# A change to a kernel

A Trainium2 kernel in Tile for eight cores. Each change is traced through the code before it is run; then its result is given, and at the end why.

## The inputs

From the reference program:

~~~python
D_MODEL = 1024
BATCH = 1
SEQ = 1024
DEPTH = 1
MIX_WIDTH = D_MODEL
HG_WIDTH = MIX_WIDTH // 2
HG_HEAD_DIM = 128
HG_HEADS = HG_WIDTH // HG_HEAD_DIM
GL_WIDTH = MIX_WIDTH - HG_WIDTH
GL_HEADS = 4
GL_DV = GL_WIDTH // GL_HEADS
GL_DK = GL_DV // 2
GL_QK = GL_HEADS * GL_DK
GATE_RANK = 16
GATE_TAU = 16.0
CHUNK = 16
N_GROUPS = 8
EXPERTS_PER_GROUP = 8
N_EXPERTS = N_GROUPS * EXPERTS_PER_GROUP
TOP_K = 2
D_EXPERT = D_MODEL // 2
MOE_BLOCK = 128
DEEPNORM_ALPHA = (2.0 * DEPTH) ** 0.25
DEEPNORM_BETA = (8.0 * DEPTH) ** -0.25
LN_EPS = 1e-5
IN_SPLITS = (HG_WIDTH, HG_WIDTH, HG_WIDTH, HG_WIDTH, GL_QK, GL_QK, GL_WIDTH, GATE_RANK, GL_WIDTH)
IN_COLS = sum(IN_SPLITS)
kernel_name = 'hymba_hgrn2_gla_hmoe_deepnorm'
_drawn_inputs = setup_float32
def setup_float32(seed: int = 0) -> dict:
    key = jax.random.key(0)
    ks = jax.random.split(key, 20)
    L = DEPTH
    f32 = jnp.float32
    def nrm(k, shape, scale):
        return jax.random.normal(k, shape, f32) * scale
    col_scale = jnp.concatenate([jnp.full((n,), DEEPNORM_BETA if i in (2, 6) else 1.0, f32)
                                 for i, n in enumerate(IN_SPLITS)])
    return {
        'x': nrm(ks[0], (BATCH, SEQ, D_MODEL), 1.0),
        'w_in': nrm(ks[1], (L, D_MODEL, IN_COLS), D_MODEL ** -0.5) * col_scale,
        'w_a2': nrm(ks[2], (L, GATE_RANK, GL_QK), GATE_RANK ** -0.5),
        'b_a': nrm(ks[3], (L, GL_QK), 0.1),
        'lb_logits': nrm(ks[4], (L + 1, HG_WIDTH), 0.5),
        'norm_h': 1.0 + nrm(ks[5], (L, HG_WIDTH), 0.02),
        'norm_g': 1.0 + nrm(ks[6], (L, GL_WIDTH), 0.02),
        'w_out': nrm(ks[7], (L, MIX_WIDTH, D_MODEL), MIX_WIDTH ** -0.5 * DEEPNORM_BETA),
        'ln1_g': 1.0 + nrm(ks[8], (L, D_MODEL), 0.02),
        'ln1_b': nrm(ks[9], (L, D_MODEL), 0.02),
        'w_group_router': nrm(ks[10], (L, D_MODEL, N_GROUPS), D_MODEL ** -0.5),
        'w_expert_router': nrm(ks[11], (L, D_MODEL, N_EXPERTS), D_MODEL ** -0.5),
        'w_gate': nrm(ks[12], (L, N_EXPERTS, D_MODEL, D_EXPERT), D_MODEL ** -0.5 * DEEPNORM_BETA),
        'w_up': nrm(ks[13], (L, N_EXPERTS, D_MODEL, D_EXPERT), D_MODEL ** -0.5 * DEEPNORM_BETA),
        'w_down': nrm(ks[14], (L, N_EXPERTS, D_EXPERT, D_MODEL), D_EXPERT ** -0.5 * DEEPNORM_BETA),
        'ln2_g': 1.0 + nrm(ks[15], (L, D_MODEL), 0.02),
        'ln2_b': nrm(ks[16], (L, D_MODEL), 0.02),
    }
def setup_float32(seed=0):
    import zlib
    import numpy as np
    out = dict(_drawn_inputs(seed))
    spreads = {}
    factors = {'w_a2': 2.684,
     'b_a': 6.441,
     'norm_h': 8.0,
     'norm_g': 8.0,
     'ln1_g': 2.947,
     'ln1_b': 2.803,
     'ln2_g': 2.863,
     'ln2_b': 2.858}
    for name, (base, spread) in spreads.items():
        noise = np.random.default_rng([zlib.crc32(name.encode()), seed]).standard_normal(out[name].shape)
        drawn = base * np.exp(spread * noise) if base else spread * noise
        out[name] = __import__('jax').numpy.asarray(drawn.astype(out[name].dtype))
    for name, factor in factors.items():
        out[name] = (out[name] * factor).astype(out[name].dtype)
    return out
def setup_inputs():
    return {k: jnp.asarray(v).astype(jnp.bfloat16) for k, v in setup_float32(0).items()}
~~~

## The kernel

This version passes the check below. Parts that the changes do not touch are left out, as marked.

~~~python
import numpy as np
import concourse.bass as bass
from concourse import mybir
from concourse.replica_groups import get_dma_mask_from_physical, logical_to_physical_core_id
from concourse.libnrt import PhysicalAddress
AXES = ("core_a", "core_b", "hbm")
NC = 8
T, D = 1024, 1024
CE = 64
NB = 2
CAP = 16 * NB
ALPHA = 2.0 ** 0.25
EPS = 1e-5
NMETA = 16
ROW = D + NMETA
BF = mybir.dt.bfloat16
# ... lines 17 to 22 left out
AX = mybir.AxisListType
GROUPS = [list(range(NC))]
# ... lines 25 to 30 left out
def _const_table():
    cols = {}
    parts = []
    def add(name, a):
# ... lines 35 to 41 left out
    add("io8", np.tile(np.arange(8), (128, 1)))
    add("io32m", np.tile(np.arange(CAP) - 256, (128, 1)))
    add("ioCm", np.tile(np.arange(CE) - 256, (128, 1)))
    add("gsub", np.tile(np.repeat(np.arange(8), 8), (128, 1)))
    return np.concatenate(parts, 1).astype(np.float32), cols
def _core_table():
    t = np.zeros((NC, 128, 8), np.float32)
    for c in range(NC):
        hg = c < 4
        t[c, :, 0] = 1.0 if hg else 0.0
        if hg:
            t[c, :, 2] = 128 ** -0.5
        else:
            t[c, :64, 1] = 1.0
            t[c, :64, 2] = 64 ** -0.5
# ... lines 57 to 62 stand in the diff
    ctab, cc = _const_table()
    consts = nc.inline_tensor(ctab.astype(mybir.dt.np(BF)), name="consts_bf")
    cores = nc.inline_tensor(_core_table(), name="core_scalars")
    sp = nc.sync
    V, A, G, PE = nc.vector, nc.scalar, nc.gpsimd, nc.tensor
    x2 = ins["x"][0]
    w_in = ins["w_in"][0]
    from contextlib import ExitStack
    with ExitStack() as es:
        kp = es.enter_context(tc.sbuf_pool(name="keep", bufs=1))
        wp = es.enter_context(tc.sbuf_pool(name="wts", bufs=1))
# ... lines 74 to 78 left out
        def core_col(i):
            return core[:, i:i + 1]
        xa = wp.tile([128, 8, 1024], BF, name="xa", tag="xa")
        w4 = wp.tile([128, 8, 512], BF, name="w4", tag="w4")
        wga = kp.tile([128, 8, 16], BF, name="wga")
        xr = x2.rearrange("(b p) d -> p b d", p=128)
        sp.dma_start(out=ct[:], in_=consts[:, :])
        sp.dma_start(out=xa[:, 0:2, :], in_=xr[:, 0:2, :])
        pid = nc.sync.partition_id()
# ... lines 88 to 96 left out
        sp.dma_start(out=w4[:, :, 128:256], in_=wr(off_f, 128))
        sp.dma_start(out=xa[:, 2:4, :], in_=xr[:, 2:4, :])
        sp.dma_start(out=wga[:], in_=w_in[:, 3072:3088].rearrange("(k p) c -> p k c", p=128))
        pid_sp = off(pid * 1, 0, 7)
        sp.dma_start(out=core[:], in_=cores[bass.ds(pid_sp, 1), :, :].rearrange("o p c -> (o p) c"))
        sp.dma_start(out=w4[:, :, 0:128], in_=wr(off_q, 128))
        sp.dma_start(out=xa[:, 4:6, :], in_=xr[:, 4:6, :])
# ... lines 104 to 107 left out
        sp.dma_start(out=a2r[64:80, :], in_=ins["w_a2"][0, :, bass.ds(off_a, 64)])
        bar = kp.tile([128, 1], BF, name="bar")
        V.memset(bar[:], 0.0)
        sp.dma_start(out=bar[0:64, :], in_=ins["b_a"][0, bass.ds(off_a, 64)].rearrange("(p o) -> p o", o=1))
        lbr = kp.tile([128, 2], BF, name="lbr")
        sp.dma_start(out=lbr[:], in_=ins["lb_logits"][:, bass.ds(off_h, 128)].rearrange("l p -> p l"))
        sp.dma_start(out=xa[:, 6:8, :], in_=xr[:, 6:8, :])
        off_v = off(1024 + h4 * 128 + g * 1536, 0, 3088)
        off_g = off(1536 + h4 * 128 + g * 1552, 0, 3472)
        sp.dma_start(out=w4[:, :, 256:384], in_=wr(off_v, 128))
        sp.dma_start(out=w4[:, :, 384:512], in_=wr(off_g, 128))
        gnr = kp.tile([128, 2], BF, name="gnr")
        sp.dma_start(out=gnr[:, 0:1], in_=ins["norm_h"][0, bass.ds(off_h, 128)].rearrange("(p o) -> p o", o=1))
        sp.dma_start(out=gnr[:, 1:2], in_=ins["norm_g"][0, bass.ds(off_h, 128)].rearrange("(p o) -> p o", o=1))
        off_t = off(pid * 128, 0, 896)
        wrg = kp.tile([128, 8, 8], BF, name="wrg")
        wre = kp.tile([128, 8, 64], BF, name="wre")
# ... lines 125 to 131 stand in the diff
            i = sp.dma_start(out=out, in_=in_)
            if len(chain) >= 4:
                tc.add_manual_dep(i.ins, chain[-4].ins.name,
# ... lines 135 to 143 stand in the diff
                    wdma(wgu[:, j, k:k + 2], ins[n][0, e].rearrange("(p k) f -> p k f", p=128)[:, k:k + 2])
            for k in range(4):
                wdma(wd[:, k], ins["w_down"][0, e, k * 128:(k + 1) * 128, :])
            wts.append((wgu, wd))
        load_expert(0)
        sp.dma_start(out=xm[:], in_=x2[bass.ds(off_t, 128), :])
        sp.dma_start(out=wrg[:], in_=ins["w_group_router"][0].rearrange("(p k) c -> p k c", p=128))
        sp.dma_start(out=wre[:], in_=ins["w_expert_router"][0].rearrange("(p k) c -> p k c", p=128))
        for i, n in enumerate(("ln1_g", "ln1_b")):
            sp.dma_start(out=lnp[:, i, :], in_=ins[n][0, :].rearrange("(p k) -> p k", p=128))
        for i, n in enumerate(("ln1_g", "ln1_b", "ln2_g", "ln2_b")):
            sp.dma_start(out=lnr[i:i + 1, :], in_=ins[n][:, :])
        onesb = kp.tile([128, 128], BF, name="onesb")
# ... lines 157 to 163 stand in the diff
        onesf = kp.tile([128, 128], F32, name="onesf")
        G.memset(onesf[:], 1.0 / D)
        identb, trib = C("ident"), C("tri")
        identf = kp.tile([128, 128], F32, name="identf")
        G.tensor_copy(identf[:], identb)
        warm = kp.tile([128, 1], F32, name="warm")
        A.preload_act_table_set("natural_log_exp_and_others")
        caus = kp.tile([128, 128], U8, name="caus")
        G.tensor_copy(caus[:], C("causal"))
        glam = kp.tile([128, 8, 16], U8, name="glam")
        V.tensor_copy(glam[:], core_col(4).unsqueeze(2).to_broadcast([128, 8, 16]))
        a2 = kp.tile([128, 128], BF, name="a2")
        V.memset(a2[:], 0.0)
# ... lines 177 to 183 stand in the diff
        V.tensor_scalar(lbd[:, 1:2], lbd[:, 1:2], 1.0, None, ALU.add)
# ... lines 185 to 192 stand in the diff
        xT = wp.tile([128, 8, 1024], BF, name="xT", tag="xT")
        with tc.sbuf_pool(name="mix", bufs=1) as mp, tc.psum_pool(name="psA", bufs=1) as pA:
            def H4(name, tag=None, bufs=1, shape=(128, 512), dt=F32):
                return mp.tile(list(shape), dt, name=name, tag=tag or name, bufs=bufs)
            def H2(name, tag=None, bufs=1, shape=(128, 4, 128)):
                return mp.tile(list(shape), BF, name=name, tag=tag or name, bufs=bufs)
            bm = H2("bm")
# ... lines 200 to 207 stand in the diff
                p = pj(name)
                for k in range(8):
                    PE.matmul(p[:], lhsT=w4[:, k, lo:lo + 128], rhs=xT[:, k, ts], start=(k == 0), stop=(k == 7))
                return p
            st = [dict() for _ in range(2)]
            def transposes(h):
                for b in range(4 * h, 4 * h + 4):
                    pt = pA.tile([128, 8, 128], BF, name="pt", tag="pt", bufs=2)
# ... lines 216 to 218 left out
            def qk(h):
# ... lines 220 to 231 left out
                A.activation(s["kpv"][:], p1[:], ACT.Identity, scale=core_col(1), bias=Bhg)
                z = H4("z", bufs=2)
                V.scalar_tensor_tensor(z[:], p1[:], core_col(0), p2s[:], ALU.mult, ALU.add)
                s["z"] = z
            def qproj(h):
                s = st[h]
                pq = proj(0, slice(h * 512, h * 512 + 512), "pq")
                s["q"] = H4("q", bufs=2)
                A.activation(s["q"][:], pq[:], ACT.Identity, scale=core_col(2))
# ... lines 241 to 266 stand in the diff
                    b = 4 * h + n
                    for k in range(8):
                        PE.matmul(pv[:, n, :], lhsT=xT[:, k, b * 128:(b + 1) * 128], rhs=w4[:, k, 256:384], start=(k == 0), stop=(k == 7))
# ... lines 270 to 275 stand in the diff
                ge = H4("ge")
                A.activation(ge[:], gc[:], ACT.Exp, scale=-1.0)
                A.activation(ge[:], ge[:], ACT.Ln, bias=1.0)
# ... lines 279 to 356 stand in the diff
                pss = pA.tile([128, 512], F32, name="pss", tag="pm", bufs=3)
                PE.matmul(pss[:], lhsT=onesb[:], rhs=sq[:], start=True, stop=True)
                og = H4("og")
                V.tensor_tensor(og[:], pof, s["gT"][:], ALU.mult)
                rr = H4("rr")
                A.activation(rr[:], pss[:], ACT.Ln, scale=1.0 / 128, bias=eps[:])
                A.activation(rr[:], rr[:], ACT.Exp, scale=-0.5)
                V.scalar_tensor_tensor(oT[:, 4 * h:4 * h + 4, :].rearrange("p n c -> p (n c)"), og[:], gain[:, 1:2], rr[:], ALU.mult, ALU.mult)
            transposes(0)
            qk(0)
            transposes(1)
# ... lines 368 to 375 stand in the diff
            wrb = mp.tile([128, 8, 72], F32, name="wrb")
            lnpf = kp.tile([128, 2, 8], F32, name="lnpf")
            G.tensor_copy(lnpf[:], lnp[:])
            G.tensor_tensor(wrf[:, :, 0:8], wrg[:], lnpf[:, 0, :].unsqueeze(2).to_broadcast([128, 8, 8]), ALU.mult)
# ... lines 380 to 391 stand in the diff
                A.copy(wcm[:], pcs[:, 0, :])
                G.tensor_tensor(wrf[:], wrf[:], wcm[:].unsqueeze(1).to_broadcast([128, 8, 72]), ALU.subtract)
                idh = kp.tile([128, 2, 128], BF, name="idh")
                a_hi = 1.1875
# ... lines 396 to 408 stand in the diff
        sp.dma_start(out=wout[:], in_=ins["w_out"][0].rearrange("(k p) d -> p k d", p=128))
        load_expert(3)
        rp = es.enter_context(tc.sbuf_pool(name="post", bufs=1))
        load_expert(4, rp)
        def table_after(name, inst):
            p = A.preload_act_table_set(name)
# ... lines 415 to 421 stand in the diff
            inc = co.remote_dma_broadcast_einops(orx[:], oT[:], remote_sem=co.sems[0], rearrange="R P S F -> S P R F")
            co.wait_inc(co.sems[0], inc, acquire=[orx[:]])
        T_ = lambda name, shape, dt=F32, **k: rp.tile(list(shape), dt, name=name, **k)
        def ln_stats(src, pfx):
            sx = T_(pfx + "st", (128, 2, 6))
            for i in range(2):
                V.bn_stats(sx[:, i, :], src(i))
            mv = T_(pfx + "mv", (128, 2))
            V.bn_aggr(mv[:], sx[:].rearrange("p a b -> p (a b)"))
            rs = T_(pfx + "rs", (128, 1))
            A.activation(rs[:], mv[:, 1:2], ACT.Ln, bias=eps[:])
            A.activation(rs[:], rs[:], ACT.Exp, scale=-0.5)
            return mv, rs
        zz = T_("zz", (128, 1024))
        xh = T_("xh", (128, ROW), BF)
        PT = T_("PT", (128, NB, 128), BF)
        xs = T_("xs", (128, NB, ROW), BF)
        xg = T_("xg", (128, NB, ROW), BF)
# ... lines 440 to 446 stand in the diff
            for hf in range(2):
                for k in range(8):
                    PE.matmul(ph[hf][:], lhsT=orx[:, k, :], rhs=wout[:, k, hf * 512:hf * 512 + 512], start=False, stop=(k == 7))
                A.copy(zz[:, hf * 512:hf * 512 + 512], ph[hf][:])
            mv, rs = ln_stats(lambda i: ph[i][:], "l1")
# ... lines 452 to 458 stand in the diff
                    V.tensor_copy(x1T[:, 0:4, :], px[:])
                else:
                    A.copy(x1T[:, 4:8, :], px[:])
# ... lines 462 to 467 stand in the diff
            A.activation(xh[:, 0:512], zz[:, 0:512], ACT.Identity, scale=rs[:], bias=nmr[:])
            lg = T_("lg", (128, 72))
            V.scalar_tensor_tensor(lg[:], pr[:], rs[:], lcst[:], ALU.mult, ALU.add)
            g8 = T_("g8", (128, 8))
            gi8 = T_("gi8", (128, 8), U32)
            V.max_with_indices(g8[:], gi8[:], lg[:, 0:8])
            gi = T_("gi", (128, 1))
            V.tensor_copy(gi[:], gi8[:, 0:1])
            oh8 = T_("oh8", (128, 8), BF)
            V.tensor_scalar(oh8[:], C("io8"), gi[:], None, ALU.is_equal)
            pp = pD.tile([128, 8], F32, name="pp", tag="pr")
            PE.matmul(pp[:], lhsT=trib, rhs=oh8[:], start=True, stop=True)
# ... lines 480 to 483 left out
            pm = T_("pm", (128, 8))
# ... lines 485 to 491 left out
            ng = T_("ng", (128, 1))
            G.tensor_scalar(ng[:], g8[:, 0:1], -1.0, None, ALU.mult)
            ge = T_("gexp", (128, 8))
            sg = T_("sg", (128, 1))
# ... lines 496 to 508 left out
            V.tensor_tensor(xh[:, 1024:1032], M1[:], M2[:], ALU.add)
            wf = T_("wf", (128, 2))
            V.tensor_scalar(dv[:, 0:1], dv[:, 1:2], 1.0, sg[:], ALU.add, ALU.mult)
            V.reciprocal(wf[:, 0:1], dv[:, 0:1])
            V.tensor_tensor(wf[:, 1:2], wf[:, 0:1], dv[:, 1:2], ALU.mult)
            V.tensor_scalar(M1[:], M1[:], wf[:, 0:1], None, ALU.mult)
            V.scalar_tensor_tensor(xh[:, 1032:1040], M2[:], wf[:, 1:2], M1[:], ALU.mult, ALU.add)
            for b in range(NB):
                lt = P[:, b, :, :].rearrange("p s i -> p (s i)")
# ... lines 518 to 525 stand in the diff
                PE.matmul(pmt[:], lhsT=lt, rhs=xh[:, 1024:ROW], start=True, stop=True)
                V.tensor_copy(xs[:, b, 1024:ROW], pmt[:])
            for b in range(NB):
                ptp = pD.tile([128, 128], BF, name="ptp", tag="ptp")
# ... lines 530 to 558 stand in the diff
                    PE.matmul(pps[:, b, :], lhsT=onesb[:], rhs=xg[:, b2, 1024:1032], start=False, stop=(b2 == b - 1))
            pmb = T_("pmb", (128, NB, 8))
            V.scalar_tensor_tensor(pmb[:], xg[:, :, 1024:1032], -256.0, pps[:], ALU.mult, ALU.add)
            for eh in range(2):
                for b in range(NB):
                    V.tensor_tensor(Pe[:, b, 4 * eh:4 * eh + 4], C("ioCm").unsqueeze(1).to_broadcast([128, 4, CE]),
                                    pmb[:, b, 4 * eh:4 * eh + 4].unsqueeze(2).to_broadcast([128, 4, CE]), ALU.is_equal)
# ... lines 566 to 572 stand in the diff
                    if k % 2 == 0:
                        V.tensor_scalar(xeT[:, k, cs], pxe[:], lnpf[:, 0, k:k + 1], lnpf[:, 1, k:k + 1], ALU.mult, ALU.add)
                    else:
# ... lines 576 to 585 stand in the diff
                pgu = pG.tile([128, 2, 4, CE], F32, name="pgu", tag="pgu", bufs=2)
                for j in range(2):
                    for fm in range(4):
                        for k in range(8):
                            PE.matmul(pgu[:, j, fm, :], lhsT=wgu[:, j, k, fm * 128:(fm + 1) * 128], rhs=xeT[:, k, es_],
                                      start=(k == 0), stop=(k == 7))
                sl = op.tile([128, 4, CE], F32, name="sl")
                i = A.activation(sl[:], pgu[:, 0], ACT.Silu)
                if e == 7:
                    table_after("natural_log_exp_and_others", i)
                hT = op.tile([128, 4, CE], BF, name="hT", bufs=3)
# ... lines 597 to 603 stand in the diff
                    order = [(fm, e) for fm in range(4) for e in range(2)] if p < 3 else [(fm, e) for e in range(2) for fm in range(4)]
# ... lines 605 to 611 stand in the diff
                    for b in range(NB):
                        PE.matmul(pcmb[b][hf][:], lhsT=Q[:, p, b, :], rhs=y[:, hf * 512:hf * 512 + 512],
                                  start=(p == 0), stop=(p == 3))
            up(0)
            for b in range(NB):
                pq2 = pG.tile([128, 4, 128], BF, name="pq2", tag="py", bufs=2)
                for pr_ in range(4):
                    PE.transpose(pq2[:, pr_, :], Pw[:, b, 2 * pr_:2 * pr_ + 2, :].rearrange("p e c -> p (e c)"), identb)
                A.copy(Q[:, :, b, :], pq2[:])
            load_expert(6)
            up(1)
            for p in range(4):
                if p < 3:
                    up(2 * p + 2)
# ... lines 626 to 638 stand in the diff
        yrx = T_("yrx", (128, NB, 1024), BF, tag="xs")
        with tc.collective(replica_groups=GROUPS, shared_outs=[yrx[:]], sems=1) as co:
            inc = co.remote_dma_broadcast_einops(yrx[:], ysend[:], remote_sem=co.sems[0], rearrange="R (S a) b c -> S (R a) b c")
            co.wait_inc(co.sems[0], inc, acquire=[yrx[:]])
        z2 = T_("z2", (128, 1024), tag="zz")
        ofin = T_("ofin", (128, 1024), BF, tag="Pe")
        with tc.psum_pool(name="psH", bufs=1) as pH:
            keep_warm(pH, "kw", identb, ysend[:, NB - 1, 512:1024], 7)
            for hf in range(2):
                c5 = slice(hf * 512, hf * 512 + 512)
                pz = pH.tile([128, 512], F32, name=f"pz{hf}")
                for b in range(NB):
                    PE.matmul(pz[:], lhsT=PT[:, b, :], rhs=yrx[:, b, c5], start=(b == 0), stop=(b == NB - 1))
                V.tensor_tensor(z2[:, c5], x1a[:, c5], pz[:], ALU.add)
            mv2, rs2 = ln_stats(lambda i: z2[:, i * 512:i * 512 + 512], "l2")
# ... lines 654 to 668 stand in the diff
~~~

## The check

Each version is built for the chip and then run in the instruction-level simulator with its race detector on. The run must end, and the outputs must be finite and agree with the reference within bounds. A version can fail by a data race, a semaphore race, a deadlock, NaN or inf, wrong values, a read of memory that it has not written, or a refusal by the build. The simulator fills memory that was never written with NaN and refuses most reads of bytes that still belong to an earlier tile. Tile gives a tile its slot at its first write; tiles of one tag take their slots in the order in which the code first writes them, while other ready work may be reordered; a deadlock over slots is found when the kernel is built. The race detector takes semaphore waits and drains, with what follows from them, as order. Queue order serves between TensorE's matmuls and transposes, except in the row-tile case below; on another engine it does not order a compute instruction's write after an earlier compute instruction's read, whatever the distance. It also counts as data races, when nothing orders them, two engines on one PSUM bank and 32-partition quadrant, reads included; two matmuls from different row tiles of one tiling mode into one bank and quadrant; and two Pool instructions in which different Q7 cores both read or both write the same 16 partitions, the cores being counted from each operand's start partition. A wait on an engine's compute instruction covers its earlier compute instructions. Most reads of SBUF or PSUM bytes last written under another tensor's name are refused, padding included.

## Change 1, to the kernel above

~~~diff
--- before.py
+++ after.py
@@ -57,6 +57,7 @@
         t[c, :, 3] = 1.0 if hg else 1.0 / 16.0
         t[c, :, 4] = 0.0 if hg else 1.0
         t[c, :, 5] = -t[c, :, 3]
+        t[c, :, 6] = -t[c, :, 4]
     return t
 def kernel(tc, ins, outs):
     nc = tc.nc
@@ -125,7 +126,7 @@
         xm = kp.tile([128, 1024], BF, name="xm")
         lnp = kp.tile([128, 2, 8], BF, name="lnp")
         lnr = kp.tile([4, 1024], BF, name="lnr")
-        SLOT = [("A0", "B0"), ("A1", "B1"), ("A2", "B2"), ("xa", "w4"), ("A3", "B3"), ("xT", "B0"), ("A0", "B1"), ("A1", "B2")]
+        SLOT = [("A0", "B0"), ("A1", "B1"), ("A2", "B2"), ("xa", "w4"), ("A3", "B3"), ("xT", "B5"), ("A0", "B0"), ("A1", "B1")]
         wts = []
         chain = []
         def wdma(out, in_):
@@ -135,9 +136,9 @@
                                   mybir.DependencyInfo(mybir.DependencyClass.Sync, mybir.DependencyReason.DATA),
                                   reason="weight stream depth")
             chain.append(i)
-        def load_expert(e, pool=None):
+        def load_expert(e, pool=None, poolA=None):
             ta, tb = SLOT[e]
-            wgu = (pool or wp).tile([128, 2, 8, 512], BF, name=f"wgu{e}", tag=ta)
+            wgu = (poolA or pool or wp).tile([128, 2, 8, 512], BF, name=f"wgu{e}", tag=ta)
             wd = (pool or wp).tile([128, 4, 1024], BF, name=f"wd{e}", tag=tb)
             for j, n in enumerate(("w_gate", "w_up")):
                 for k in range(0, 8, 2):
@@ -157,7 +158,7 @@
         V.memset(onesb[:], 1.0)
         rsel = kp.tile([4, 4, 128], BF, name="rsel")
         V.tensor_copy(rsel[:], C("ident")[0:4, 0:4].unsqueeze(2).to_broadcast([4, 4, 128]))
-        zer = kp.tile([128, 512], BF, name="zer")
+        zer = kp.tile([128, 128], BF, name="zer")
         V.memset(zer[:], 0.0)
         eps = kp.tile([128, 1], F32, name="eps")
         V.memset(eps[:], EPS)
@@ -177,7 +178,7 @@
         V.tensor_scalar(a2[:, 0:64], a2r[:], core_col(4), None, ALU.mult)
         bcol = kp.tile([128, 1], F32, name="bcol")
         V.tensor_scalar(bcol[:], bar[:], core_col(4), None, ALU.mult)
-        lbd = kp.tile([128, 6], F32, name="lbd")
+        lbd = kp.tile([128, 8], F32, name="lbd")
         V.tensor_tensor(lbd[:, 0:1], lbr[:, 1:2], lbr[:, 0:1], ALU.subtract)
         V.tensor_scalar(lbd[:, 0:1], lbd[:, 0:1], 80.0, None, ALU.min)
         A.activation(lbd[:, 1:2], lbd[:, 0:1], ACT.Exp)
@@ -185,8 +186,9 @@
         V.reciprocal(lbd[:, 1:2], lbd[:, 1:2])
         V.tensor_tensor(lbd[:, 2:3], lbd[:, 1:2], core_col(0), ALU.mult)
         V.tensor_tensor(lbd[:, 3:4], core_col(0), lbd[:, 2:3], ALU.subtract)
-        V.tensor_scalar(lbd[:, 4:5], lbd[:, 3:4], -1.0, None, ALU.mult)
-        Ahg, Bhg, nBhg = lbd[:, 2:3], lbd[:, 3:4], lbd[:, 4:5]
+        V.tensor_scalar(lbd[:, 4:5], lbd[:, 3:4], 1e-18, None, ALU.max)
+        A.activation(lbd[:, 5:6], lbd[:, 4:5], ACT.Ln)
+        Ahg, Bhg, lnB = lbd[:, 2:3], lbd[:, 3:4], lbd[:, 5:6]
         gain = kp.tile([128, 2], F32, name="gain")
         oT = kp.tile([128, 8, 128], BF, name="oT")
         orx = kp.tile([128, 8, 128], BF, name="orx")
@@ -200,8 +202,8 @@
             G.memset(bm[:], 1.0)
             G.memset(bm[:, :, 0:1], 0.0)
             wup = pA.tile([128, 512], F32, name="wup", tag="pm", bufs=3)
-            for i in range(6):
-                PE.matmul(wup[:], lhsT=zer[:, 0:128], rhs=zer[:], start=True, stop=True)
+            for i in range(22):
+                PE.matmul(wup[:, 0:128], lhsT=zer[:], rhs=onesb[:], start=True, stop=True)
             def pj(name):
                 return pA.tile([128, 512], F32, name=name, tag="pj", bufs=3)
             def proj(lo, ts, name):
@@ -241,26 +243,25 @@
             def gates(h):
                 s = st[h]
                 z = s["z"]
-                zc = H4("zc")
-                V.tensor_scalar(zc[:], z[:], 40.0, 0.0, ALU.add, ALU.min)
-                V.tensor_scalar(z[:], z[:], -40.0, None, ALU.max)
+                zm = H4("zm")
+                V.tensor_scalar(zm[:], z[:], -40.0, None, ALU.max)
                 ee = H4("ee")
-                A.activation(ee[:], z[:], ACT.Exp, scale=-1.0)
+                A.activation(ee[:], zm[:], ACT.Exp, scale=-1.0)
                 l2 = H4("l2")
                 A.activation(l2[:], ee[:], ACT.Ln, bias=1.0)
                 l1 = H4("l1")
                 A.activation(l1[:], ee[:], ACT.Ln, bias=1.0, scale=Ahg)
+                sg = H4("sg")
+                A.activation(sg[:], l2[:], ACT.Exp, scale=-1.0, bias=lnB)
+                V.scalar_tensor_tensor(l2[:], z[:], core_col(6), l2[:], ALU.mult, ALU.max)
                 V.tensor_tensor(l1[:], l1[:], l2[:], ALU.subtract)
-                V.scalar_tensor_tensor(l1[:], zc[:], core_col(4), l1[:], ALU.mult, ALU.add)
-                sg = H4("sg")
-                A.activation(sg[:], l2[:], ACT.Exp, scale=-1.0)
                 kk = s["kpv"]
-                V.scalar_tensor_tensor(kk[:], sg[:], nBhg, s["kpv"][:], ALU.mult, ALU.add)
+                (G if h == 0 else V).tensor_tensor(kk[:], kk[:], sg[:], ALU.subtract)
                 s["kk"] = kk
                 bb = H4("bb", bufs=2, shape=(128, 4, 128))
                 V.tensor_tensor_scan(bb[:].rearrange("p n c -> p (n c)"), bm[:].rearrange("p n c -> p (n c)"), l1[:], 0.0, ALU.mult, ALU.add)
                 s["bb"] = bb
-            def vg(h):
+            def vproj(h):
                 s = st[h]
                 pv = pA.tile([128, 4, 128], F32, name="pv", tag="pj", bufs=3)
                 for n in range(4):
@@ -270,6 +271,8 @@
                 v = H2("v", bufs=2)
                 A.copy(v[:], pv[:])
                 s["v"] = v
+            def gproj(h):
+                s = st[h]
                 pg = proj(384, slice(h * 512, h * 512 + 512), "pg")
                 gc = H4("gc", bufs=2)
                 V.tensor_scalar(gc[:], pg[:], -40.0, None, ALU.max)
@@ -279,78 +282,113 @@
                 A.activation(ge[:], ge[:], ACT.Exp, scale=-1.0)
                 G.tensor_tensor(gc[:], gc[:], ge[:], ALU.mult)
                 s["gT"] = gc
-            def scores(h):
+            def prep(h):
                 s = st[h]
                 bb = s["bb"]
                 b4 = bb[:].rearrange("p n (i c) -> p n i c", c=16)
                 mid = b4[:, :, :, 7]
+                bE = bb[:].rearrange("p n (i c) -> p n i c", c=32)[:, :, :, 31]
                 t0 = H4("t0", shape=(128, 4, 8, 16))
                 V.tensor_tensor(t0[:], b4, mid.unsqueeze(3).to_broadcast([128, 4, 8, 16]), ALU.subtract)
+                t0f = t0[:].rearrange("p n i c -> p (n i c)")
+                tb = H4("tb", shape=(128, 4, 32), bufs=2)
+                mp_ = mid.rearrange("p n (g e) -> p n g e", e=2)
+                G.tensor_tensor(tb[:, :, 0:4], mp_[:, :, :, 1], mp_[:, :, :, 0], ALU.subtract)
+                G.tensor_tensor(tb[:, :, 4:12].rearrange("p n (g e) -> p n g e", e=2), bE.unsqueeze(3).to_broadcast([128, 4, 4, 2]), mp_, ALU.subtract)
+                G.tensor_copy(tb[:, :, 12:14], mid[:, :, 0:2])
+                G.tensor_tensor(tb[:, :, 14:20].rearrange("p n (g e) -> p n g e", e=2), mp_[:, :, 1:4], bE[:, :, 0:3].unsqueeze(3).to_broadcast([128, 4, 3, 2]), ALU.subtract)
+                G.tensor_tensor(tb[:, :, 29:30], bE[:, :, 1:2], bE[:, :, 0:1], ALU.subtract)
+                G.tensor_tensor(tb[:, :, 30:32], bE[:, :, 2:3].to_broadcast([128, 4, 2]), bE[:, :, 0:2], ALU.subtract)
+                G.tensor_tensor(tb[:, :, 20:24], bE[:, :, 3:4].to_broadcast([128, 4, 4]), bE, ALU.subtract)
+                G.memset(tb[:, :, 24:25], 0.0)
+                G.tensor_copy(tb[:, :, 25:29], bE)
                 ek = H4("ek")
-                A.activation(ek[:], t0[:].rearrange("p n i c -> p (n i c)"), ACT.Exp, scale=core_col(5))
+                A.activation(ek[:], t0f, ACT.Exp, scale=core_col(5))
+                A.activation(tb[:], tb[:], ACT.Exp, scale=core_col(3))
                 eq = H4("eq")
-                A.activation(eq[:], t0[:].rearrange("p n i c -> p (n i c)"), ACT.Exp, scale=core_col(3))
-                tb = H4("tb", shape=(128, 4, 10, 8))
-                V.tensor_tensor(tb[:, :, 0:8, :], mid.unsqueeze(3).to_broadcast([128, 4, 8, 8]),
-                                mid.unsqueeze(2).to_broadcast([128, 4, 8, 8]), ALU.subtract)
-                V.tensor_copy(tb[:, :, 8, :], mid)
-                V.tensor_tensor(tb[:, :, 9, :], bb[:, :, 127:128].to_broadcast([128, 4, 8]), mid, ALU.subtract)
-                V.tensor_scalar(tb[:], tb[:], 0.0, None, ALU.min)
-                A.activation(tb[:], tb[:], ACT.Exp, scale=core_col(3))
-                gb = H4("gb", shape=(128, 4), bufs=2)
-                A.activation(gb[:], bb[:, :, 127], ACT.Exp, scale=core_col(3))
-                s["gb"] = gb
-                kt = H4("kt", shape=(128, 4, 8, 16))
-                V.tensor_tensor(kt[:].rearrange("p n i c -> p (n i c)"), ek[:], s["kk"][:], ALU.mult)
+                A.activation(eq[:], t0f, ACT.Exp, scale=core_col(3))
+                s["tb"] = tb
+                eo = lambda t: t.rearrange("p (n g e c) -> p n g e c", n=4, g=4, e=2)
+                ng = lambda t: t.rearrange("p n g c -> p (n g) c")
+                kte = H2("kte", bufs=2, shape=(128, 4, 4, 16))
+                kw = H2("kw", bufs=2, shape=(128, 4, 4, 2, 16))
+                kg = H2("kg", bufs=2, shape=(128, 4, 4, 2, 16))
+                bc = lambda t, n: t.unsqueeze(3).to_broadcast([128, 4, t.shape[2], n])
+                V.tensor_tensor(kte[:], eo(ek[:])[:, :, :, 0], eo(s["kk"][:])[:, :, :, 0], ALU.mult)
+                V.tensor_tensor(kw[:, :, :, 1], eo(ek[:])[:, :, :, 1], eo(s["kk"][:])[:, :, :, 1], ALU.mult)
                 qh = H2("qh", bufs=2)
-                V.tensor_tensor(qh[:].rearrange("p n c -> p (n c)"), eq[:], s["q"][:], ALU.mult)
-                ke = H2("ke", bufs=1)
-                G.tensor_tensor(ke[:].rearrange("p n (i c) -> p n i c", c=16), kt[:], tb[:, :, 9, :].unsqueeze(3).to_broadcast([128, 4, 8, 16]), ALU.mult)
+                (G if h == 0 else V).tensor_tensor(qh[:].rearrange("p n c -> p (n c)"), eq[:], s["q"][:], ALU.mult)
+                tk = tb[:, :, 4:12].rearrange("p n (g e) -> p n g e", e=2)
+                V.tensor_tensor(kw[:, :, :, 0], kte[:], bc(tb[:, :, 0:4], 16), ALU.mult)
+                V.tensor_tensor(kg[:, :, :, 0], kte[:], bc(tk[:, :, :, 0], 16), ALU.mult)
+                V.tensor_tensor(kg[:, :, :, 1], kw[:, :, :, 1], bc(tk[:, :, :, 1], 16), ALU.mult)
+                kgf = kg[:].rearrange("p n g e c -> p n g (e c)")
+                kx = H2("kx", bufs=2, shape=(128, 4, 3, 32))
+                V.tensor_tensor(kx[:, :, 1:3], kgf[:, :, 0:2], bc(tb[:, :, 30:32], 32), ALU.mult)
+                V.tensor_tensor(kx[:, :, 0:1], kgf[:, :, 0:1], bc(tb[:, :, 29:30], 32), ALU.mult)
+                qg = H2("qg", bufs=2)
+                G.tensor_tensor(qg[:].rearrange("p n (i c) -> p n i c", c=16), qh[:].rearrange("p n (i c) -> p n i c", c=16), bc(tb[:, :, 12:20], 16), ALU.mult)
+                ke = H2("ke", bufs=2)
+                G.tensor_tensor(ke[:].rearrange("p n (i c) -> p n i c", c=32), kgf, bc(tb[:, :, 20:24], 32), ALU.mult)
                 qe = H2("qe", bufs=2)
-                G.tensor_tensor(qe[:].rearrange("p n (i c) -> p n i c", c=16), qh[:].rearrange("p n (i c) -> p n i c", c=16),
-                                tb[:, :, 8, :].unsqueeze(3).to_broadcast([128, 4, 8, 16]), ALU.mult)
-                s["qe"] = qe
+                G.tensor_tensor(qe[:].rearrange("p n (i c) -> p n i c", c=32), qg[:].rearrange("p n (i c) -> p n i c", c=32), bc(tb[:, :, 24:28], 32), ALU.mult)
+                s.update(qe=qe, ke=ke, qg=qg, qh=qh, kte=kte, kw=kw, kgf=kgf, kx=kx)
+            def scores(h):
+                s = st[h]
                 scT = H2("scT", bufs=2)
                 G.memset(scT[:], 0.0)
                 psc = pA.tile([128, 4, 128], F32, name="psc", tag="pm", bufs=3)
-                PE.matmul(psc[:].rearrange("p a b -> p (a b)"), lhsT=zer[:, 0:128], rhs=zer[:], start=True, stop=False, skip_group_check=True)
-                for i in range(8):
-                    w = 16 * (i + 1)
-                    kh = H2("kh", bufs=3, shape=(128, 4, i + 1, 16))
-                    V.tensor_tensor(kh[:], kt[:, :, 0:i + 1, :], tb[:, :, i, 0:i + 1].unsqueeze(3).to_broadcast([128, 4, i + 1, 16]), ALU.mult)
-                    for n in range(4):
-                        PE.matmul(psc[0:w, n, 16 * i:16 * i + 16], lhsT=kh[:, n].rearrange("p i c -> p (i c)"),
-                                  rhs=qh[:, n, 16 * i:16 * i + 16], start=False, stop=(i == 7), skip_group_check=True)
+                PE.matmul(psc[:].rearrange("p a b -> p (a b)"), lhsT=zer[:], rhs=bm[:].rearrange("p n c -> p (n c)"), start=True, stop=False, skip_group_check=True)
+                cf = lambda t: t.rearrange("p e c -> p (e c)")
+                def mm(r0, n, c0, lhsT, rhs):
+                    PE.matmul(psc[r0:r0 + lhsT.shape[1], n, c0:c0 + rhs.shape[1]], lhsT=lhsT, rhs=rhs, start=False, stop=True, skip_group_check=True)
+                qh, qg, kgf, kx = s["qh"], s["qg"], s["kgf"], s["kx"]
+                for n in range(4):
+                    for i in range(4):
+                        mm(32 * i, n, 32 * i, s["kte"][:, n, i], qh[:, n, 32 * i:32 * i + 16])
+                        mm(32 * i, n, 32 * i + 16, cf(s["kw"][:, n, i]), qh[:, n, 32 * i + 16:32 * i + 32])
+                for n in range(4):
+                    mm(0, n, 32, kgf[:, n, 0], qg[:, n, 32:64])
+                    mm(32, n, 64, kgf[:, n, 1], qg[:, n, 64:96])
+                    mm(64, n, 96, kgf[:, n, 2], qg[:, n, 96:128])
+                    mm(0, n, 64, kx[:, n, 0], qg[:, n, 64:96])
+                    mm(0, n, 96, cf(kx[:, n, 1:3]), qg[:, n, 96:128])
                 V.copy_predicated(scT[:], caus[:].unsqueeze(1).to_broadcast([128, 4, 128]), psc[:])
                 s["scT"] = scT
+            def state(h):
+                s = st[h]
                 pk = pA.tile([128, 4, 128], BF, name="pk", tag="pt", bufs=2)
                 for n in range(4):
-                    PE.transpose(pk[:, n, :], ke[:, n, :], identb)
+                    PE.transpose(pk[:, n, :], s["ke"][:, n, :], identb)
                 kT = H2("kT")
                 A.copy(kT[:], pk[:])
                 pu = pA.tile([128, 4, 128], F32, name="pu", tag="pm", bufs=3)
                 for n in range(4):
                     PE.matmul(pu[:, n, :], lhsT=kT[:, n, :], rhs=s["v"][:, n, :], start=True, stop=True)
                 s["pu"] = pu
+                s["S"] = []
+                for n in range(4):
+                    if h == 1 and n == 3:
+                        break
+                    Sn = mp.tile([128, 128], F32, name="S", tag="S", bufs=3)
+                    if h == 0 and n == 0:
+                        V.tensor_copy(Sn[:], pu[:, n, :])
+                    else:
+                        V.scalar_tensor_tensor(Sn[:], Sst[0][:], s["tb"][:, n, 28:29], pu[:, n, :], ALU.mult, ALU.add)
+                    Sb = mp.tile([128, 128], BF, name="Sb", tag="Sb", bufs=8)
+                    A.copy(Sb[:], Sn[:])
+                    Sst[0] = Sn
+                    Sbs.append(Sb)
+            Sbs = [None]
             Sst = [None, None]
             def output(h):
                 s = st[h]
                 po = pA.tile([128, 4, 128], F32, name="po", tag="pj", bufs=3)
                 for n in range(4):
-                    first = h == 0 and n == 0
-                    PE.matmul(po[:, n, :], lhsT=s["v"][:, n, :], rhs=s["scT"][:, n, :], start=True, stop=first)
-                    if not first:
-                        PE.matmul(po[:, n, :], lhsT=Sst[1][:], rhs=s["qe"][:, n, :], start=False, stop=True)
-                    if h == 1 and n == 3:
-                        break
-                    Sn = mp.tile([128, 128], F32, name="S", tag="S", bufs=2)
-                    if first:
-                        V.tensor_copy(Sn[:], s["pu"][:, n, :])
-                    else:
-                        V.scalar_tensor_tensor(Sn[:], Sst[0][:], s["gb"][:, n:n + 1], s["pu"][:, n, :], ALU.mult, ALU.add)
-                    Sb = mp.tile([128, 128], BF, name="Sb", tag="Sb", bufs=8)
-                    A.copy(Sb[:], Sn[:])
-                    Sst[0], Sst[1] = Sn, Sb
+                    Sb = Sbs[4 * h + n]
+                    PE.matmul(po[:, n, :], lhsT=s["v"][:, n, :], rhs=s["scT"][:, n, :], start=True, stop=Sb is None)
+                    if Sb is not None:
+                        PE.matmul(po[:, n, :], lhsT=Sb[:], rhs=s["qe"][:, n, :], start=False, stop=True)
                 sq = H2("sq", shape=(128, 512))
                 pof = po[:].rearrange("p n c -> p (n c)")
                 A.activation(sq[:], pof, ACT.Square)
@@ -368,8 +406,10 @@
             gates(0)
             qk(1)
             qproj(0)
+            prep(0)
             gates(1)
             qproj(1)
+            vproj(0)
             V.tensor_scalar(gain[:, 0:1], gnr[:, 1:2], core_col(4), None, ALU.mult)
             V.scalar_tensor_tensor(gain[:, 1:2], gnr[:, 0:1], core_col(0), gain[:, 0:1], ALU.mult, ALU.add)
             wrf = kp.tile([128, 8, 72], F32, name="wrf")
@@ -380,12 +420,11 @@
             G.tensor_tensor(wrf[:, :, 8:72], wre[:], lnpf[:, 0, :].unsqueeze(2).to_broadcast([128, 8, 64]), ALU.mult)
             G.tensor_tensor(wrb[:, :, 0:8], wrg[:], lnpf[:, 1, :].unsqueeze(2).to_broadcast([128, 8, 8]), ALU.mult)
             G.tensor_tensor(wrb[:, :, 8:72], wre[:], lnpf[:, 1, :].unsqueeze(2).to_broadcast([128, 8, 64]), ALU.mult)
-            wsum = mp.tile([128, 2, 72], F32, name="wsum")
             def router_prep():
+                pcs = pA.tile([128, 2, 72], F32, name="pcs", tag="pm", bufs=3)
                 for j, w in enumerate((wrf, wrb)):
-                    V.tensor_reduce(wsum[:, j, :], w[:].rearrange("p k c -> p c k"), AX.X, ALU.add)
-                pcs = pA.tile([128, 2, 72], F32, name="pcs", tag="pm", bufs=3)
-                PE.matmul(pcs[:].rearrange("p a b -> p (a b)"), lhsT=onesf[:], rhs=wsum[:].rearrange("p a b -> p (a b)"), start=True, stop=True)
+                    for k in range(8):
+                        PE.matmul(pcs[:, j, :], lhsT=onesf[:], rhs=w[:, k, :], start=(k == 0), stop=(k == 7))
                 lcst = kp.tile([128, 72], F32, name="lcst")
                 A.activation(lcst[:], pcs[:, 1, :], ACT.Copy, scale=float(D))
                 wcm = kp.tile([128, 72], F32, name="wcm")
@@ -396,13 +435,17 @@
                 G.tensor_scalar(idh[:, 0, :], C("ident"), a_hi, None, ALU.mult)
                 G.tensor_scalar(idh[:, 1, :], C("ident"), ALPHA - a_hi, None, ALU.mult)
                 return lcst, idh
-            vg(0)
             scores(0)
-            vg(1)
-            lcst, idh = router_prep()
+            state(0)
+            gproj(0)
+            vproj(1)
+            prep(1)
             output(0)
             scores(1)
+            state(1)
+            gproj(1)
             output(1)
+            lcst, idh = router_prep()
         wout = wp.tile([128, 8, 1024], BF, name="wout", tag="xT")
         load_expert(1)
         load_expert(2)
@@ -415,7 +458,7 @@
             tc.add_manual_dep(p.ins, inst.ins.name, mybir.DependencyInfo(mybir.DependencyClass.Sync, mybir.DependencyReason.DATA),
                               reason="table set order")
         def keep_warm(pool, tag, lhsT, rhs, n):
-            f = pool.tile([128, 512], F32, name="kw", tag=tag)
+            f = pool.tile([128, 512], F32, name="kw", tag=tag, bufs=2 if tag == "pgu" else 1)
             for _ in range(n):
                 PE.matmul(f[:], lhsT=lhsT, rhs=rhs, start=True, stop=True)
         with tc.collective(replica_groups=GROUPS, shared_outs=[orx[:]], sems=1) as co:
@@ -440,7 +483,17 @@
         P = T_("P", (128, NB, 8, 16), BF)
         with tc.psum_pool(name="psD", bufs=1) as pD:
             ph = [pD.tile([128, 512], F32, name=f"ph{hf}") for hf in range(2)]
-            keep_warm(pD, "kw", identb, oT[:, 4:8, :].rearrange("p n c -> p (n c)"), 4)
+            lnb = T_("lnb", (128, 3, 1024), BF)
+            x1a = T_("x1a", (128, 1024))
+            for i in range(4):
+                for hf in range(2):
+                    c5 = slice(hf * 512, hf * 512 + 512)
+                    pl = pD.tile([128, 512], F32, name="pl", tag=f"px{hf}")
+                    PE.matmul(pl[:], lhsT=rsel[:, i, :], rhs=lnr[:, c5], start=True, stop=True)
+                    if i == 1:
+                        A.activation(x1a[:, c5], pl[:], ACT.Copy, scale=ALPHA)
+                    else:
+                        (A.copy if i else V.tensor_copy)(lnb[:, (0, 0, 1, 2)[i], c5], pl[:])
             for hf in range(2):
                 for j in range(2):
                     PE.matmul(ph[hf][:], lhsT=idh[:, j, :], rhs=xm[:, hf * 512:hf * 512 + 512], start=(j == 0), stop=False)
@@ -452,7 +505,7 @@
             x1T = T_("x1T", (128, 8, 128))
             zk = zz[:].rearrange("p (d k) -> p k d", k=8)
             for hf in range(2):
-                px = pD.tile([128, 4, 128], F32, name=f"px{hf}")
+                px = pD.tile([128, 4, 128], F32, name=f"px{hf}", tag=f"px{hf}")
                 for k in range(4):
                     PE.transpose(px[:, k, :], zk[:, hf * 4 + k, :], identf[:])
                 if hf == 0:
@@ -462,6 +515,7 @@
             pr = pD.tile([128, 72], F32, name="pr", tag="pr")
             for k in range(8):
                 PE.matmul(pr[:], lhsT=x1T[:, k, :], rhs=wrf[:, k, :], start=(k == 0), stop=(k == 7))
+            keep_warm(pD, "kw", identb, xh[:, 512:1024], 5)
             nmr = T_("nmr", (128, 1))
             V.scalar_tensor_tensor(nmr[:], mv[:, 0:1], -1.0, rs[:], ALU.mult, ALU.mult)
             V.tensor_scalar(xh[:, 512:1024], zz[:, 512:1024], rs[:], nmr[:], ALU.mult, ALU.add)
@@ -518,8 +572,8 @@
                 for hf in range(2):
                     px2 = pD.tile([128, 512], F32, name="px2", tag=f"ph{hf}")
                     PE.matmul(px2[:], lhsT=lt, rhs=xh[:, hf * 512:hf * 512 + 512], start=True, stop=True)
-                    if hf == 0:
-                        A.copy(xs[:, b, 0:512], px2[:])
+                    if hf == 0 or b == 0:
+                        A.copy(xs[:, b, hf * 512:hf * 512 + 512], px2[:])
                     else:
                         V.tensor_copy(xs[:, b, 512:1024], px2[:])
                 pmt = pD.tile([128, NMETA], F32, name="pmt", tag="pmt")
@@ -530,29 +584,20 @@
                 PE.transpose(ptp[:], P[:, b, :, :].rearrange("p s i -> p (s i)"), identb)
                 last = A.copy(PT[:, b, :], ptp[:])
         table_after("silu_and_others", last)
-        load_expert(5)
+        load_expert(5, rp, wp)
         with tc.collective(replica_groups=GROUPS, shared_outs=[xg[:]], sems=1) as co:
             inc = co.remote_dma_broadcast_einops(xg[:], xs[:], remote_sem=co.sems[0], rearrange="R (S a) b c -> S (R a) b c")
             co.wait_inc(co.sems[0], inc, acquire=[xg[:]])
         Pe = T_("Pe", (128, NB, 8, CE), BF)
-        Pw = T_("Pw", (128, NB, 8, CE), BF)
+        Pw = Pe
         NS = 8 * CE
         xeT = T_("xeT", (128, 8, NS), BF)
         Q = T_("Q", (128, 4, NB, 128), BF)
         xgk = xg[:, :, 0:1024].rearrange("p b (d k) -> p b k d", k=8)
-        with tc.psum_pool(name="psF", bufs=1) as pF:
-            lnb = T_("lnb", (128, 3, 1024), BF)
-            x1a = T_("x1a", (128, 1024))
-            for i in range(4):
-                for hf in range(2):
-                    c5 = slice(hf * 512, hf * 512 + 512)
-                    pl = pF.tile([128, 512], F32, name="pl", tag="pxe", bufs=6)
-                    PE.matmul(pl[:], lhsT=rsel[:, i, :], rhs=lnr[:, c5], start=True, stop=True)
-                    if i == 1:
-                        A.activation(x1a[:, c5], pl[:], ACT.Copy, scale=ALPHA)
-                    else:
-                        (A.copy if i else V.tensor_copy)(lnb[:, (0, 0, 1, 2)[i], c5], pl[:])
-            pps = pF.tile([128, NB, 8], F32, name="pps")
+        ysend = T_("ysend", (128, NB, 1024), BF, tag="x1T")
+        with tc.psum_pool(name="psG", bufs=1) as pG, tc.sbuf_pool(name="mo", bufs=2) as op:
+            keep_warm(pG, "pgu", identb, xs[:, NB - 1, 512:1024], 6)
+            pps = pG.tile([128, NB, 8], F32, name="pps", tag="py", bufs=2)
             for b in range(NB):
                 PE.matmul(pps[:, b, :], lhsT=trib, rhs=xg[:, b, 1024:1032], start=True, stop=(b == 0))
                 for b2 in range(b):
@@ -566,7 +611,7 @@
             for eh in range(2):
                 cs = slice(eh * NS // 2, (eh + 1) * NS // 2)
                 for k in range(8):
-                    pxe = pF.tile([128, NS // 2], F32, name="pxe", tag="pxe", bufs=6)
+                    pxe = pG.tile([128, NS // 2], F32, name="pxe", tag=f"c{k % 4}")
                     for b in range(NB):
                         PE.matmul(pxe[:], lhsT=xgk[:, b, k, :], rhs=Pe[:, b, 4 * eh:4 * eh + 4].rearrange("p e c -> p (e c)"),
                                   start=(b == 0), stop=(b == NB - 1))
@@ -576,10 +621,10 @@
                         A.activation(xeT[:, k, cs], pxe[:], ACT.Identity, scale=lnpf[:, 0, k:k + 1], bias=lnpf[:, 1, k:k + 1])
             for b in range(NB):
                 G.tensor_tensor(Pw[:, b], Pe[:, b], xg[:, b, 1032:1040].unsqueeze(2).to_broadcast([128, 8, CE]), ALU.mult)
-        ysend = T_("ysend", (128, NB, 1024), BF, tag="x1T")
-        with tc.psum_pool(name="psG", bufs=1) as pG, tc.sbuf_pool(name="mo", bufs=2) as op:
-            pcmb = [[pG.tile([128, 512], F32, name=f"pc{b}{hf}") for hf in range(2)] for b in range(NB)]
+            pcmb = [[pG.tile([128, 512], F32, name=f"pc{b}{hf}", tag=f"c{2 * b + hf}") for hf in range(2)] for b in range(NB)]
             hTs = {}
+            ycopy = []
+            yy = T_("yy", (128, 2, 1024), BF, tag="xg")
             def up(e):
                 wgu = wts[e][0]
                 es_ = slice(e * CE, e * CE + CE)
@@ -597,7 +642,7 @@
                 V.tensor_tensor(hT[:], sl[:], pgu[:, 1], ALU.mult)
                 hTs[e] = hT
             def down(p):
-                y = op.tile([128, 1024], BF, name="y")
+                y = yy[:, p % 2]
                 for hf in range(2):
                     c5 = slice(hf * 512, hf * 512 + 512)
                     py = pG.tile([128, 512], F32, name="py", tag="py", bufs=2)
@@ -605,7 +650,7 @@
                     for fm, e in order:
                         PE.matmul(py[e * CE:e * CE + CE, :], lhsT=hTs[2 * p + e][:, fm, :], rhs=wts[2 * p + e][1][:, fm, c5],
                                   start=(fm == 0), stop=(fm == 3), skip_group_check=True)
-                    (V.tensor_copy if hf == 0 else A.copy)(y[:, c5], py[:])
+                    ycopy.append((V.tensor_copy if hf == 0 else A.copy)(y[:, c5], py[:]))
                 return y
             def combine(p, y):
                 for hf in range(2):
@@ -626,13 +671,15 @@
                 y = down(p)
                 if p == 0:
                     load_expert(7)
+                    ar = op.tile([128, 1], F32, name="ar", bufs=1)
+                    V.tensor_scalar(ar[:], rs[:], ALPHA, None, ALU.mult)
+                    i0 = V.scalar_tensor_tensor(zz[:], zz[:], mv[:, 0:1], lnb[:, 0, :], ALU.subtract, ALU.mult)
+                    V.scalar_tensor_tensor(x1a[:], zz[:], ar[:], x1a[:], ALU.mult, ALU.add)
+                    tc.add_manual_dep(i0.ins, ycopy[0].ins.name, mybir.DependencyInfo(mybir.DependencyClass.Sync, mybir.DependencyReason.DATA),
+                                      reason="residual in the slack of the expert phase")
                 if p < 3:
                     up(2 * p + 3)
                 combine(p, y)
-            ar = op.tile([128, 1], F32, name="ar", bufs=1)
-            V.tensor_scalar(ar[:], rs[:], ALPHA, None, ALU.mult)
-            V.scalar_tensor_tensor(zz[:], zz[:], mv[:, 0:1], lnb[:, 0, :], ALU.subtract, ALU.mult)
-            V.scalar_tensor_tensor(x1a[:], zz[:], ar[:], x1a[:], ALU.mult, ALU.add)
             for hf in range(2):
                 for b in range(NB):
                     (V.tensor_copy if b == 0 else A.copy)(ysend[:, b, hf * 512:hf * 512 + 512], pcmb[b][hf][:])
@@ -654,15 +701,20 @@
             V.scalar_tensor_tensor(z2[:], z2[:], mv2[:, 0:1], lnb[:, 1, :], ALU.subtract, ALU.mult)
             V.scalar_tensor_tensor(ofin[:], z2[:], rs2[:], lnb[:, 2, :], ALU.mult, ALU.add)
         oall = wp.tile([128, 8, 1024], BF, name="oall", tag="xa")
-        with tc.collective(replica_groups=GROUPS, shared_outs=[oall[:]], sems=1) as co:
-            for arm in tc.SwitchCoreId([mybir.EngineType.Pool, mybir.EngineType.SP]):
+        orow = outs[0][0].rearrange("(b p) d -> p b d", p=128)
+        with tc.collective(replica_groups=GROUPS, shared_outs=[oall[:]], sems=NC) as co:
+            for arm in tc.SwitchCoreId([mybir.EngineType.Pool, mybir.EngineType.SP, mybir.EngineType.Activation]):
                 r = arm.logical % NC
                 base = arm.logical - r
                 phys = [logical_to_physical_core_id(base + k, arm.node_id_4) for k in range(NC)]
                 masks = [get_dma_mask_from_physical(q_, phys[0]) for q_ in phys]
                 dst = PhysicalAddress.from_phys(phys[0])
-                co.remote_dma(oall[:, r, :], ofin[:], remote_sem=co.sems[0], pid=dst.pnc, routing_id=dst.rid, dma_engine_mask=masks[r])
-                if r == 0:
-                    co.wait_inc(co.sems[0], sum(bin(k).count("1") for k in masks), acquire=[oall[:]])
-                    for b in range(0, 8, 2):
-                        sp.dma_start(out=outs[0][0].rearrange("(b p) d -> p b d", p=128)[:, b:b + 2], in_=oall[:, b:b + 2, :])
+                if r:
+                    co.remote_dma(oall[:, r, :], ofin[:], remote_sem=co.sems[r], pid=dst.pnc, routing_id=dst.rid, dma_engine_mask=masks[r])
+                else:
+                    co.wait_entry_barrier(synchronizes=[oall[:]])
+                    sp.dma_start(out=orow[:, 0], in_=ofin[:])
+                    for k in (1, 2, 4, 5, 6, 3, 7):
+                        co.wait_inc(co.sems[k], bin(masks[k]).count("1"), acquire=[oall[:, k, :]])
+                    for j, k in enumerate((1, 2, 4, 5, 6, 3, 7)):
+                        (sp if j % 2 else A).dma_start(out=orow[:, k], in_=oall[:, k, :])
~~~

### Trace

1. Hunks in order.
 - `_core_table` gains column 6, the negated column 4.
 - `SLOT` moves experts 5, 6 and 7 to (xT,B5), (A0,B0), (A1,B1); `load_expert` gains `poolA`.
 - `zer` shrinks to [128,128]; `lbd` grows to 8 columns, with `lnB` in column 5.
 - `wup` runs 22 matmuls of 128 columns.
 - `gates` drops `zc`, adds `zm`, and folds the clamp into a max.
 - `vg` splits into `vproj` and `gproj`; `scores` splits into `prep`, `scores`, `state`; `output` reads `Sbs`.
 - `wsum` goes; `pcs` is accumulated by 16 matmuls; call order changes.
 - `keep_warm` gains bufs for `pgu`; in psD the `lnb`/`x1a` broadcast moves in under tags px0/px1, and a `keep_warm` on `xh` is added after `pr`.
 - The xs copies are rebalanced, expert 5 loads from two pools, psF merges into psG, `Pw = Pe`, and `yy` takes tag xg.
 - The residual moves into p == 0; the final gather uses one semaphore per source core and DMAs from two queues.

2. Gates. On HGRN2 cores column 6 is 0, so the max of 0·z and `l2` is `l2`. On GLA cores it is -1, so the max of -z and `l2` equals softplus(-z), also below the -40 clamp. `lnB` is Ln of max(B, 1e-18): for GLA about -41.4, which subtracts about 1e-18 from `kk`; for HGRN2 exp(-l2+lnB) is B·sigmoid. `sg` is traced before the rewrite of `l2`, so that rewrite waits for the Exp. Values stay right.

3. `tb` columns written: 0:4, 4:12, 12:14, 14:20, 20:24, 24, 25:29, 29, 30:32. All 32 are covered before the in-place Exp. `tb[:, n, 28:29]` is exp of bE[3], the whole-chunk decay that `gb` held.

4. Score algebra by group of 32. For i=0, `kte` is 16 columns to rows 0:16 against queries 0:16; `kw` is 32 columns to rows 0:32 against queries 16:32, with the even half carried from the even to the odd middle. For i=3 the rows start at 96 and end at 112 or 128. Across groups, `qg` of group g is relative to bE[g-1]: `kgf` 0, 1, 2 serve queries 32, 64, 96; `kx` 0 carries bE1-bE0 for queries 64:96; `kx` 1:3 carries bE2-bE0 and bE2-bE1 for 96:128. Every causal pair is covered exactly once.

5. Could accumulation in `psc` go wrong? The first matmul multiplies `zer` by `bm`, which is finite ones and zeros, giving zeros with all bits set; later ones have start=False and add. The Trainium skill says a matmul without first_mm adds where the bit is set. All contractions span 128 rows, so there is one row tile, and column starts are 0, 32, 64, 96. Closed.

6. State indices. `Sbs` starts [None]; h=0 appends indices 1 to 4, h=1 appends 5 to 7 and breaks at n=3. `output` uses 0..3, then 4..7. Seven `Sb` tiles fit 8 slots; each `S` step needs the running tile and the new one, and `S` has 3 slots. Closed.

7. PSUM. psA: pt 2, pj 3, pm 3 = 8 banks. psD: ph0, ph1, px0, px1, pr, kw, pmt, ptp = 8. psG: c0–c3, pgu 2, py 2 = 8. `pcs` starts its second group after the first has finished, so a cleared bit costs nothing.

8. Could the new slots deadlock? `load_expert(6)` waits for `wd0`, last read in `down(0)`, traced later. `down(0)` needs experts 0 and 1 and `hT` tiles, all loaded earlier on the queue; it does not need load 6. `load_expert(7)` takes A1 and B1, last read in `up(1)` and `down(0)`, both traced earlier. wgu5 under xT follows `wout`. No cycle shows.

9. Space after the mix pool closes: B5 +8192 bytes, Pw -2048, two y slots -4096, `zer` -768, a net of +1280 bytes. The total cannot be formed with lines left out, so nothing rests on it.

10. The moved broadcast in psD reads `rsel` and `lnr`, both written before. `pl` under px0/px1 is copied out before `px` takes the slot. `x1a` gets i == 1 and `lnb` slots 0, 1, 2 get i = 0, 2, 3 with the same index map. Closed.

11. The added warm call is `keep_warm(pD, "kw", identb, xh[:, 512:1024], 5)`. Who writes xh columns 512:1024 before it? `xh = T_("xh", (128, ROW), BF)` only declares the tile, with its own tag. Between that line and the call stand declarations, the `pl` broadcast, `ph`, `zz`, `ln_stats`, `px`, `x1T` and `pr`; none writes `xh`. The omitted spans in this stretch all appear in the diff, so no hidden line fills it. The first writers are `V.tensor_scalar(xh[:, 512:1024], zz[:, 512:1024], rs[:], nmr[:], ...)`, two statements after the call, then the ScalarE write of 0:512.

12. Could dependency tracking turn this into a read after that write? Tracing follows program order: the matmuls are readers ahead of the writer, so the only edge is write-after-read, making the writer wait for the matmuls. `keep_warm` then streams 512 columns per partition that no instruction wrote under this name, five times. The bytes at that place are either never written or left from another tile, such as a mix-pool tile. The `kw` result is never consumed, so no output value changes, but the read itself is what is refused.

13. The psG warm call reads `xs[:, NB-1, 512:1024]`, written for b=1 in psD. `keep_warm` in psH reads `ysend`, also written. Only the `xh` call comes ahead of its data.

14. Tail: `Pw` overwrites `Pe` in place after the pxe matmuls; `yy` waits for the last reader of `xg`; each source has its own semaphore, counted by its mask. Core 0 sends from `ofin` directly after the entry barrier. These close.

15. Weighing: the rewritten attention algebra and the slots hold. The read of `xh` before its first write is present on every schedule, since program order fixes it and no edge can reverse it. The forecast is a refused read of unwritten or foreign bytes at the warm-up matmuls ahead of the routing.

Verdict before the run: it reads memory that it has not written, or goes out of bounds (chance of passing: 6 in 100).

### Result

The version read memory that it had not written, or went out of bounds.

~~~text
concourse.bass_interp.WorkerFailure: Worker process crashed during simulation: 1 (exit code 1), 2 (exit code 1), 3 (exit code 1), 4 (exit code 1), 5 (exit code 1), 6 (exit code 1), 7 (exit code 1), 8 (exit code 1)
Worker 1 raised RuntimeError: Attempt to read data for sbuf tensor xh_878 (id: 130) accessed memory that's potentially conflicting with
- q_431 (line 198, id: 71)
(The other workers' errors are in this exception's `raised`, and on stderr.)
~~~

## Trying a fix

Step 11 found this fault. Worker 1's `xh_878` (id 130) is the `xh` of the added five-matmul warm call in psD; `q_431` (line 198, id 71) is the mix-pool tile whose bytes still lie there. The call has to follow the first write of columns 512:1024.

~~~diff
--- before.py
+++ after.py
@@ -516,8 +516,8 @@
             for k in range(8):
                 PE.matmul(pr[:], lhsT=x1T[:, k, :], rhs=wrf[:, k, :], start=(k == 0), stop=(k == 7))
-            keep_warm(pD, "kw", identb, xh[:, 512:1024], 5)
             nmr = T_("nmr", (128, 1))
             V.scalar_tensor_tensor(nmr[:], mv[:, 0:1], -1.0, rs[:], ALU.mult, ALU.mult)
             V.tensor_scalar(xh[:, 512:1024], zz[:, 512:1024], rs[:], nmr[:], ALU.mult, ALU.add)
+            keep_warm(pD, "kw", identb, xh[:, 512:1024], 5)
             A.activation(xh[:, 0:512], zz[:, 0:512], ACT.Identity, scale=rs[:], bias=nmr[:])
             lg = T_("lg", (128, 72))
~~~

The five matmuls now read exactly the columns that the preceding VectorE instruction writes, so Tile makes them wait for it. That write needs only `zz`, `rs` and `nmr`, none of which waits for the warm matmuls, so no cycle arises. No tile, slot or bank count changes, and the earlier build already reached simulation. The remaining risk is a fault hidden behind this crash, in the expert phase or the seven-semaphore tail, which had not been reached. Chance of passing: 80 in 100.

The patched version passed the check.

The pass confirms in the simulator that the moved call cures the fault; no chip ran the patched version. It keeps all of the change and gives up only the early start of the five warm matmuls, which now wait for the VectorE write. Reading `oT[:, 4:8, :]` instead, as the call before the change did, would avoid that wait. No hunk was tested alone.

## Why change 1 failed

The deciding rule is that most reads of SBUF or PSUM bytes last written under another tensor's name are refused, even for a result that nothing uses; it comes from the check. A call traced ahead of the writer gets only a write-after-read edge. Before the change the psD warm call read `oT[:, 4:8, :]`, which `output(1)` had already written, and nothing read `xh` ahead of its writers.

On a chip the stale bytes would only feed the `kw` bank, which `keep_warm` writes with `start=True` and no printed line reads, so the outputs would not change: only the checker objects. A chip run: not run.

The trace in hindsight. Step 11 decided it, and step 12 rightly excluded a reversed edge and named a mix-pool tile as a possible earlier owner. Step 11's "two statements after the call" is a miscount: `nmr = T_("nmr", (128, 1))` and the `V.scalar_tensor_tensor` stand between, so the writer is the third statement.

Step 8's "all loaded earlier on the queue" is false for the `hT` tiles, which `up(0)` and `up(1)` compute, the latter traced after `load_expert(6)`; `up(1)` does not need load 6, so no cycle follows.

The pass of the patched version settles in the simulator the doubts over scores, `Sbs` and the final gather, all of which it keeps.

To carry over. When a warm-up or dummy instruction is added, check that its operand is already written at that point in program order, even where its result is thrown away.
